# A change to a kernel

A Trainium2 kernel in raw Bass. Each change is traced through the code before it is run; then its result is given, and at the end why.

## The inputs

From the reference program:

~~~python
D_MODEL = 1024
BATCH = 1
SEQ = 512
DEPTH = 2
BLOCK = 128
RET_HEADS = 4
RET_DIM = 128
SB_HEADS = 8
SB_DIM = 64
DIFF_HEADS = 8
DIFF_DIM = 64
REL_BUCKETS = 32
REL_MAX_DIST = 128
D_FF = 2816
CONV_W = 3
ALPHA = (2 * DEPTH) ** 0.25
BETA = (8 * DEPTH) ** -0.25
LN_EPS = 1e-5
ROPE_BASE = 10000.0
RET_W = RET_HEADS * RET_DIM
SB_W = SB_HEADS * SB_DIM
EVEN_IN = 4 * RET_W + 3 * SB_W
EVEN_SPLITS = [RET_W, 2 * RET_W, 3 * RET_W, 4 * RET_W, 4 * RET_W + SB_W, 4 * RET_W + 2 * SB_W]
DIFF_W = DIFF_HEADS * 2 * DIFF_DIM
ODD_IN = 3 * DIFF_W
N_EVEN = (DEPTH + 1) // 2
N_ODD = DEPTH // 2
DEPTH_2 = 1
MEM_LEN = 256
EPS = 1e-6
SSD_INNER = 2 * D_MODEL
SSD_HEAD_DIM = 64
SSD_HEADS = SSD_INNER // SSD_HEAD_DIM
SSD_GROUPS = 4
SSD_HPG = SSD_HEADS // SSD_GROUPS
SSD_STATE = 128
SSD_CONV = 5
SSD_CHUNK = 128
SSD_XBC = SSD_INNER + 2 * SSD_GROUPS * SSD_STATE
ATTN_HEAD_DIM = 64
ATTN_Q_HEADS = D_MODEL // ATTN_HEAD_DIM
ATTN_KV_HEADS = 4
ATTN_WINDOW = 128
ATTN_BLOCK = 128
def setup_inputs(seed=0):
    out = dict(first_inputs(seed))
    for name, value in second_inputs(seed + 1).items():
        if name != "x":
            out[name + "_2"] = value
    return out
def setup_inputs(seed=0):
    import zlib
    import numpy as np
    out = dict(_drawn_inputs(seed))
    spreads = {}
    factors = {'lam_q1': 8.0,
     'lam_q2': 2.918,
     'lam_k2': 4.496,
     'subln_g': 8.0,
     'conv_b': 4.76,
     'norm_mix_g_2': 3.53,
     'conv_b_2': 3.3,
     'ssd_norm_g_2': 5.574,
     'attn_sink_2': 64.0,
     'norm_xattn_g_2': 8.0,
     'norm_mem_g_2': 8.0,
     'norm_ffn_g_2': 4.266,
     'norm_final_g_2': 8.058,
     'd_skip_2': 8.0}
    for name, (base, spread) in spreads.items():
        noise = np.random.default_rng([zlib.crc32(name.encode()), seed]).standard_normal(out[name].shape)
        drawn = base * np.exp(spread * noise) if base else spread * noise
        out[name] = __import__('jax').numpy.asarray(drawn.astype(out[name].dtype))
    for name, factor in factors.items():
        out[name] = (out[name] * factor).astype(out[name].dtype)
    return out
~~~

## The kernel

This version passes the check below. Parts that the changes do not touch are left out, as marked.

~~~python
import math
from contextlib import ExitStack
import numpy as np
import concourse.bass as bass
from concourse import mybir
F32 = mybir.dt.float32
F32R = mybir.dt.float32r
ALU = mybir.AluOpType
ACT = mybir.ActivationFunctionType
AX_X = mybir.AxisListType.X
ds = bass.ds
P = 128
S = 512
CH = S // P
D = 1024
KD = D // P
FF = 2816
KF = FF // P
# ... lines 19 to 25 left out
RING = 4
BLK = 8
# ... lines 28 to 38 left out
UB, TB = {}, {}
_u = _t = 0
for _name, _tiles, _blocks in STAGES:
    UB[_name], TB[_name] = _u, _t
# ... lines 43 to 57 left out
CONST = {}
# ... lines 59 to 63 left out
XH, XL = 0, 8
BIG = 16
RES = 60
TMP = 68
N_SLOTS = 76
HALF = 256
# ... lines 70 to 74 left out
        first = n.start if isinstance(n, slice) else n
        for start, count, tensor in self.regions:
# ... lines 77 to 80 left out
    def at(self, first, offset, lo=0, hi=S):
# ... lines 82 to 85 left out
class Units:
    def __init__(self, base, i=0, per=0):
        self.base, self.i, self.per = base, i, per
    def __add__(self, k):
        return Units(self.base + k, self.i, self.per)
    @property
    def slot(self):
        return self.base % RING
    @property
    def count(self):
        return self.i * self.per + self.base
    @property
    def in_slot(self):
        return self.i * (self.per // RING) + self.base // RING
class Spare:
    def __init__(self, bank, n):
        self.bank, self.in_bank = bank, n
class PsBank:
    def __init__(self, ps, b):
        self.ps, self.b = ps, b
# ... lines 106 to 108 left out
class Tiles:
    def __init__(self, base, i=0, per=0):
        self.base, self.i, self.per = base, i, per
    def __add__(self, k):
        return Tiles(self.base + k, self.i, self.per)
    @property
    def bank(self):
        return self.base % 2
    @property
    def in_bank(self):
        return self.i * (self.per // 2) + self.base // 2
def ffn_stage_numbers(stage):
    return {"up0": 0, "down0": 0, "up1": 1, "down1": 1, "ffn_in": 2, "ffn_out": 2}[stage]
def build(nc, dram, out):
    ctx = ExitStack()
    with ctx:
        base = (nc.sbuf_base + 63) // 64 * 64
        ctx.enter_context(nc.sbuf_tensor("arena_room", [P, N_SLOTS * S + 16], F32))
        def place(name, first, n, dtype):
            return first, n, nc.alloc_sbuf_tensor_at(name, [P, n, S], dtype, offset=base + first * S * 4)
        A = Slots(place("big", BIG, RES - BIG, F32), place("res_tmp", RES, N_SLOTS - RES, F32))
        AR = Slots(place("x_split", XH, BIG, F32R), place("big_r", BIG, RES - BIG, F32R))
        w_raw = ctx.enter_context(nc.sbuf_tensor("w_raw", [P, RING, BLK * P], F32))
        w_hi = ctx.enter_context(nc.sbuf_tensor("w_hi", [P, RING, BLK * P], F32R))
        w_lo = ctx.enter_context(nc.sbuf_tensor("w_lo", [P, RING, BLK * P], F32R))
        par = ctx.enter_context(nc.sbuf_tensor("par", [P, N_PAR], F32))
        const = ctx.enter_context(nc.sbuf_tensor("const", [P, N_CONST], F32))
        small = ctx.enter_context(nc.sbuf_tensor("small", [P, 128], F32))
        acc = [ctx.enter_context(nc.psum_tensor(f"acc{b}", [P, S], F32)) for b in range(2)]
        ps = ctx.enter_context(nc.psum_tensor("ps", [P, 6, S], F32))
        ident = const[:, CONST["ident"]:CONST["ident"] + P]
# ... lines 140 to 147 left out
        def sem(name):
            return ctx.enter_context(nc.semaphore(name))
        landed = [sem(f"w_landed{i}") for i in range(RING)]
        hi_done, lo_done, units_used = sem("w_hi_done"), sem("w_lo_done"), sem("w_units_used")
        acc += [PsBank(ps, b) for b in (2, 3)]
        acc_free = [sem(f"acc_free{b}") for b in range(4)]
# ... lines 154 to 200 left out
        def ev(name):
            name = SHARED.get(name, (name, 0))[0]
            if name not in s:
                s[name] = sem(name)
            return s[name]
        def nth(name, n):
            return n + SHARED[name][1]
        def table_of_exp_and_ln(act):
            act.add_instruction(mybir.InstLoadActFuncSet(
                name=nc.get_next_instruction_name(), act_func_set_id=6, engine=mybir.EngineType.Activation))
# ... lines 211 to 219 left out
        def load_unit(sp, u, wait=True):
            if wait:
                sp.wait_ge(lo_done, (u + (-RING)).count + 1)
            n = u.count
            src = dram["stream"][n] if isinstance(n, int) else dram["stream"][ds(n, 1)].rearrange("a p n -> p (a n)")
            sp.dma_start(w_raw[:, u.slot], src).then_inc(landed[u.slot], 16)
        def split_hi(act, u):
            if isinstance(u.count, int) and u.count >= N_UNITS:
                return
            act.wait_ge(landed[u.slot], 16 * (u.in_slot + 1))
            if u.base >= RING:
                act.wait_ge(units_used, (u + (-RING)).count + 1)
            act.activation(w_hi[:, u.slot], w_raw[:, u.slot], ACT.Copy).then_inc(hi_done, 1)
        def split_lo(dve, u):
            if isinstance(u.count, int) and u.count >= N_UNITS:
                return
            dve.wait_ge(hi_done, u.count + 1)
            dve.tensor_tensor(w_lo[:, u.slot], w_raw[:, u.slot], w_hi[:, u.slot].bitcast(F32),
                              ALU.subtract).then_inc(lo_done, 1)
        def product_tile(pe, u, t, hi, lo, blocks=(8,), n=S, ready=None):
            pe.wait_ge(acc_free[t.bank], t.in_bank + 1)
            a, k, total = acc[t.bank], 0, sum(blocks)
            parts = [slice(at, at + HALF) for at in range(0, n, HALF)]
            for m in blocks:
                pe.wait_ge(lo_done, u.count + 1)
                for b in range(m):
                    if ready is not None:
                        pe.wait_ge(ev(ready[0]), ready[1] + k + 1)
                    wh = w_hi[:, u.slot, b * P:(b + 1) * P]
                    wl = w_lo[:, u.slot, b * P:(b + 1) * P]
                    for w, x in ((wh, hi), (wh, lo), (wl, hi)):
                        for h in parts:
                            mm = pe.matmul(a[:, h], w, AR[:, x + k, h], start=(k == 0 and w is wh and x == hi and h.start == 0),
                                           stop=(k == total - 1 and w is wl), skip_group_check=True)
# ... lines 254 to 259 stand in the diff
            if isinstance(i, int) and 4 * i + j < 4:
                return Tiles(TB[stage] + j) if j < 2 else Spare(j, HEAD[stage])
            return Tiles(TB[stage] + j - 2, i, 4)
        def half_tile(pe, u, t, hi, lo, blocks, h, start=True, free=True, done=False, tail=False,
                      ready=None, between=()):
            if free:
                pe.wait_ge(acc_free[t.bank], t.in_bank + 1)
            a, k, total = acc[t.bank], 0, sum(blocks)
            cols = slice(HALF * h, HALF * h + HALF)
            for n, m in enumerate(blocks):
                pe.wait_ge(lo_done, u.count + 1)
                for b in range(m):
                    if ready is not None:
                        pe.wait_ge(ev(ready[0]), ready[1] + k + 1)
                    wh = w_hi[:, u.slot, b * P:(b + 1) * P]
                    wl = w_lo[:, u.slot, b * P:(b + 1) * P]
                    for w, x in ((wh, hi), (wh, lo), (wl, hi)):
                        mm = pe.matmul(a[:, cols], w, AR[:, x + k, cols], start=(start and k == 0 and w is wh and x == hi),
                                       stop=(k == total - 1 and w is wl), skip_group_check=True)
                    k += 1
                if done:
                    mm.then_inc(units_used, 1)
# ... lines 282 to 289 left out
        def tail_pe(pe, stage, hi, lo, blocks, c):
            r, per = TAIL[stage], len(blocks)
            norm = [lambda e: ln_sum_pe(e, c, 0, stage), lambda e: ln_var_pe(e, c, 0)]
            for h in range(2):
                for n in range(KD - r, KD):
                    between = norm[n - (KD - r):][:1] if per == 1 else norm
                    half_tile(pe, Units(UB[stage] + per * n), tail_tile(stage, n, h), hi, lo, blocks, h,
                              done=(h == 1), tail=True, between=between if h == 1 else ())
        def head_pe(pe, stage, hi, lo, ready, c, before):
            norm = [lambda e: ln_sum_pe(e, c, 1, before), lambda e: ln_var_pe(e, c, 1)]
            for h in range(2):
                for j in range(4):
                    half_tile(pe, Units(UB[stage] + j), tile_of(stage, j), hi, lo, (8,), h, start=(h == 0), free=(h == 0),
                              done=(h == 1), ready=None if j else (ready[0], ready[1] + KD * h),
                              between=norm[j:j + 1] if h == 0 else ())
            with pe.Fori(1, dict((a, b) for a, b, _ in STAGES)[stage] // 4) as i:
                for j in range(4):
                    product_tile(pe, Units(UB[stage] + j, i, 4), tile_of(stage, j, i), hi, lo)
        def linear_pe(pe, stage, hi, lo, blocks=(8,), n=S, ready=None):
# ... lines 309 to 319 left out
        def tile_done(eng, u, units=1):
            eng.wait_ge(units_used, u.count + units)
        def evacuated(eng, t):
            eng.wait_ge(acc_free[t.bank], t.in_bank + 2)
        def stage_evacuated(eng, stage):
            tiles = dict((a, b) for a, b, _ in STAGES)[stage] - 2 * (stage in HEAD)
            for k in (2, 1):
                evacuated(eng, Tiles(TB[stage] + tiles - k))
# ... lines 328 to 367 left out
        def ln_lo_dve(dve, c, h, b, k):
            dve.wait_ge(ev("x_hi"), KD * (LN_HALF[c] + h) + KD + k + 1)
            dve.scalar_tensor_tensor(AR[:, XL + k, half(h)], A[:, RES + k, half(h)], col(b, k),
                                     AR[:, XH + k, half(h)].bitcast(F32), ALU.add, ALU.subtract).then_inc(ev("x_lo"), 1)
# ... lines 372 to 391 left out
        def tail_dve(dve, stage, c, g, b):
# ... lines 393 to 401 left out
            def out_half(n, h):
# ... lines 403 to 407 left out
                dve.scalar_tensor_tensor(x, x, ALPHA, acc[t.bank][:, half(h)], ALU.mult, ALU.add).then_inc(acc_free[t.bank], 1)
# ... lines 409 to 463 left out
        def input_act(act):
            for k in range(KD):
                act.wait_ge(ev("x_t"), nth("x_t", k + 1))
                act.activation(AR[:, XH + k], ps[:, k % 6], ACT.Copy).then_inc(ev("x_hi"), 1)
# ... lines 468 to 482 left out
        def even_in_pe(pe):
            def body(i, ready=None):
                for j in range(4):
                    product_tile(pe, Units(UB["even_in"] + j, i, 4), Tiles(TB["even_in"] + j, i, 4), XH, XL,
                                 ready=None if j else ready)
# ... lines 488 to 491 left out
        def even_in_act(act):
            def rotary(i):
                for j in range(4):
# ... lines 495 to 500 left out
                    act.activation(x[64:P], acc[t.bank][0:64], ACT.Copy).then_inc(ev("rot_swap"), 1)
# ... lines 502 to 505 left out
            def rest(first, n, func, scale=1.0):
                def body(i):
                    for j in range(4):
# ... lines 509 to 511 left out
                        act.activation(A.at(BIG, 4 * i + (first + j)), acc[t.bank][:], func,
                                       scale=scale).then_inc(acc_free[t.bank], 1)
# ... lines 514 to 519 left out
        def even_in_dve(dve):
            dve.wait_ge(ev("tables_in"), 16)
            for n in range(8):
# ... lines 523 to 526 left out
                dve.tensor_tensor(y, acc[t.bank][:], A[:, COS], ALU.mult).then_inc(acc_free[t.bank], 1)
# ... lines 528 to 548 left out
        def even_vt_act(act):
            for n, v in enumerate(V_TILES):
                act.wait_ge(ev("ev_vt"), nth("ev_vt", n + 1))
                act.activation(A[:, v], ps[:, n % 6], ACT.Copy).then_inc(ev("ev_vtok"), 1)
# ... lines 553 to 592 left out
        def ret_act(act):
            table_of_exp_and_ln(act)
            act.wait_ge(ev("bias_out"), 16)
            for pair in PAIRS:
# ... lines 597 to 600 left out
                for h in pair:
# ... lines 602 to 604 left out
                    act.activation(o(h), acc[h % 2][:], ACT.Copy).then_inc(ev("ret_o_sb"), 1)
# ... lines 606 to 615 left out
                for h in pair:
                    act.wait_ge(ev("ret_y"), h + 1)
                    act.activation(AR[:, YH + h], o(h), ACT.Copy).then_inc(ev("y_hi"), 1)
# ... lines 619 to 653 left out
        def sb_pe(pe):
# ... lines 655 to 665 left out
            def sums(h):
                pe.wait_ge(ev("sb_sp"), h + 1)
                for c in range(CH):
                    for e in range(c, CH):
                        n = LEN[e]
                        at = OFF[c] + LEN[c] - n
                        mm = pe.matmul(packed(h)[:, at:at + n], tri if e == c else negones,
                                       sb_work(h)[:, OFF[e]:OFF[e] + n], start=False, stop=True,
                                       skip_group_check=True)
                mm.then_inc(ev("sb_arg"), 1)
            def values(h):
                pe.wait_ge(ev("sb_a"), h + 1)
                if h % 2 == 0:
                    if h >= 4:
                        pe.wait_ge(ev("y_lo"), RET_H + h // 2 - 1)
                    else:
                        pe.wait_ge(ev("ret_o_sb"), RET_H)
                r = sb_half(h)
                for c in range(CH):
                    mm = pe.matmul(acc[h // 2 % 2][r, c * P:S],
                                   A[:, SV + h // 2, c * P + 64 * (h % 2):c * P + 64 * (h % 2) + 64],
                                   sb_work(h)[:, OFF[c]:OFF[c] + LEN[c]], start=(c == 0), stop=(c == 3),
                                   skip_group_check=True)
                mm.then_inc(ev("sb_o"), 1)
# ... lines 690 to 697 left out
        def sb_act(act):
# ... lines 699 to 715 left out
            def result(t):
                act.wait_ge(ev("sb_o"), 2 * t + 2)
                act.activation(AR[:, YH + 4 + t], acc[t % 2][:], ACT.Copy).then_inc(ev("y_hi"), 1)
# ... lines 719 to 725 left out
        def sb_dve(dve):
# ... lines 727 to 742 left out
            def result(t):
                dve.wait_ge(ev("y_hi"), RET_H + t + 1)
                dve.tensor_tensor(AR[:, YL + 4 + t], acc[t % 2][:], AR[:, YH + 4 + t].bitcast(F32),
                                  ALU.subtract).then_inc(ev("y_lo"), 1)
# ... lines 747 to 768 left out
        def mixer_out_dve(dve, stage, c, g, b):
            for n in range(KD - TAIL[stage]):
# ... lines 771 to 774 left out
                dve.scalar_tensor_tensor(A[:, RES + n], A[:, RES + n], ALPHA, acc[t.bank][:],
                                         ALU.mult, ALU.add).then_inc(acc_free[t.bank], 1)
# ... lines 777 to 785 left out
        def conv_up_act(act, stage):
            f = ffn_stage_numbers(stage)
            def body(i):
                for q in range(2):
                    up, gate, act_gate, prod = pair_work(q)
# ... lines 791 to 800 left out
                    act.activation(act_gate, gate, ACT.Silu).then_inc(ev("silu"), 1)
                    act.wait_ge(ev("prod"), n + 1)
                    act.activation(AR.at(GH, 2 * i + q), prod, ACT.Copy).then_inc(ev("g_hi"), 1)
# ... lines 804 to 806 left out
        def conv_up_dve(dve, stage):
            f = ffn_stage_numbers(stage)
            def body(i):
                for q in range(2):
                    up, gate, act_gate, prod = pair_work(q)
                    for m, x in ((0, up), (1, gate)):
# ... lines 813 to 821 left out
                        dve.scalar_tensor_tensor(x[:, 2:S], a[:, 0:S - 2], col(f"cw{f}", tile), x[:, 2:S],
                                                 ALU.mult, ALU.add).then_inc(acc_free[t.bank], 1)
# ... lines 824 to 835 left out
        def down_pe(pe, stage):
            f = ffn_stage_numbers(stage)
            for j in range(KD - TAIL.get(stage, 0)):
                product_tile(pe, Units(UB[stage] + 3 * j), Tiles(TB[stage] + j), GH, GL, DOWN,
                             ready=None if j else ("g_lo", KF * f))
# ... lines 841 to 846 left out
        def down_act(act, stage, c=None, b=None):
# ... lines 848 to 870 left out
        def down_dve(dve, stage, c=None, g=None, b=None):
# ... lines 872 to 874 left out
            for n in range(KD - TAIL.get(stage, 0)):
# ... lines 876 to 884 left out
                dve.scalar_tensor_tensor(x, x, ALPHA if c is not None else 1.0, acc[t.bank][:],
                                         ALU.mult, ALU.add).then_inc(acc_free[t.bank], 1)
# ... lines 887 to 913 left out
        def bias_act(act):
            act.wait_ge(ev("const_in"), 32)
            act.wait_ge(ev("bias_row"), 1)
            act.activation(two_slots(BIAS_ROW, slice(0, 8)).rearrange("p (b n) -> p b n", b=2), ps[0:8, 0:2, 0:320],
                           ACT.Copy).then_inc(ev("bias_row_sb"), 1)
# ... lines 919 to 935 left out
        def copy_tiles_act(act, stage, first, n, base, scale=1.0):
            def body(i):
                for j in range(4):
# ... lines 939 to 941 left out
                    act.activation(A.at(base, 4 * i + (first + j)), acc[t.bank][:], ACT.Copy,
                                   scale=scale).then_inc(acc_free[t.bank], 1)
# ... lines 944 to 972 left out
        def d_stat(it, k, n=1):
# ... lines 974 to 979 left out
        def diff_pe(pe):
            def scores(it):
                h, qt = divmod(it, CH)
# ... lines 983 to 992 left out
            def turn(it):
                pe.wait_ge(ev("d_w"), it + 1)
                if it >= 2:
                    pe.wait_ge(ev("d_wt"), it - 1)
                for c in range(it % CH + 1):
                    mm = pe.transpose(ps[:, 4 + it % 2, c * P:(c + 1) * P], d_soft(it, 0)[:, c * P:(c + 1) * P],
                                      ident)
                mm.then_inc(ev("d_t"), 1)
            def values(h, c):
                pe.wait_ge(ev("d_wt"), CH * (h + 1))
                if h >= 2 and c == 0:
                    pe.wait_ge(ev("d_rstd"), h - 1)
                mm = pe.matmul(acc[h % 2][:, c * P:S], A[:, DV + h, c * P:(c + 1) * P],
                               A[:, TMP + 4 * (h % 2) + c, c * P:S], start=(c == 0), stop=(c == 3))
                if c == 3:
                    mm.then_inc(ev("d_o"), 1)
# ... lines 1009 to 1023 left out
        def diff_act(act):
# ... lines 1025 to 1031 left out
            def turned(it):
                h, qt = divmod(it, CH)
                act.wait_ge(ev("d_t"), it + 1)
                if qt == 0 and h >= 2:
                    act.wait_ge(ev("d_o"), h - 1)
                act.activation(A[:, TMP + 4 * (h % 2):TMP + 4 * (h % 2) + qt + 1, qt * P:(qt + 1) * P],
                               ps[:, 4 + it % 2, 0:P * (qt + 1)].rearrange("p (c n) -> p c n", n=P),
                               ACT.Copy).then_inc(ev("d_wt"), 1)
# ... lines 1040 to 1050 left out
            def y_hi(h):
                act.wait_ge(ev("d_y"), h + 1)
                act.activation(AR[:, DYH + h], A[:, DQ + h], ACT.Copy).then_inc(ev("y_hi"), 1)
# ... lines 1054 to 1065 left out
        def diff_dve(dve):
            def biased(it):
                h, qt = divmod(it, CH)
# ... lines 1069 to 1078 left out
            def combine(it):
                nk = P * (it % CH + 1)
                e0, e1 = d_soft(it, 0)[:, 0:nk], d_soft(it, 1)[:, 0:nk]
                dve.wait_ge(ev("d_exp"), 2 * (it + 1))
                dve.reciprocal(d_stat(it, 6, 2), d_stat(it, 4, 2)).then_inc(ev("d_recip"), 1)
                dve.wait_ge(ev("d_recip"), it + 1)
                dve.tensor_scalar(e0, e0, d_stat(it, 6), None, ALU.mult).then_inc(ev("d_w0"), 1)
                dve.tensor_tensor(d_stat(it, 7), d_stat(it, 7), NEG_LAM, ALU.mult).then_inc(ev("d_coef"), 1)
                dve.wait_ge(ev("d_w0"), it + 1)
                dve.wait_ge(ev("d_coef"), it + 1)
                dve.scalar_tensor_tensor(e0, e1, d_stat(it, 7), e0, ALU.mult, ALU.add).then_inc(ev("d_w"), 1)
# ... lines 1090 to 1134 left out
        def rms_hi_act(act, c, k):
            act.wait_ge(ev("rms_h"), KD * c + k + 1)
            act.activation(AR[:, XH + k], A[:, TMP + k], ACT.Copy).then_inc(ev("h_hi"), 1)
# ... lines 1138 to 1207 left out
        def mem_hi_act(act):
            act.wait_ge(ev("resid_x"), 4 * KD)
            for k in range(KD):
                act.wait_ge(ev("mem_n"), nth("mem_n", k + 1))
                act.activation(mem_r(MEM_H, k), mem_a(MEM_N, k), ACT.Copy).then_inc(ev("mem_hi"), 1)
# ... lines 1213 to 1224 left out
        def kv_pe(pe, n):
            u, t = Units(UB["xkv"] + n), Tiles(TB["xkv"] + n)
            pe.wait_ge(acc_free[t.bank], t.in_bank + 1)
            pe.wait_ge(lo_done, u.count + 1)
            pe.wait_ge(ev("mem_lo"), nth("mem_lo", KD))
            for k in range(KD):
                wh = w_hi[:, u.slot, k * P:(k + 1) * P]
                wl = w_lo[:, u.slot, k * P:(k + 1) * P]
# ... lines 1233 to 1235 left out
            mm.then_inc(units_used, 1)
        def kv_act(act, n):
            u, t = Units(UB["xkv"] + n), Tiles(TB["xkv"] + n)
            tile_done(act, u)
            act.activation(mem_a(MEM_KV, n), acc[t.bank][:, 0:MEM], ACT.Copy).then_inc(acc_free[t.bank], 1)
# ... lines 1241 to 1356 left out
        def conv5_dve(dve, t, count, m, x):
            a = acc[t.bank]
            dve.wait_ge(ev("c5_now"), count + 1)
            for n, j in enumerate((0, 1, 3, 4)):
# ... lines 1361 to 1363 left out
                if n < 3:
                    ins.then_inc(ev("c5_tap"), 1)
                    dve.wait_ge(ev("c5_tap"), 3 * count + n + 1)
                else:
                    ins.then_inc(acc_free[t.bank], 1)
        def bcdt_act(act):
# ... lines 1370 to 1406 left out
            for k in range(2):
                h, g = slice(32 * k, 32 * k + 32), slice(32 - 32 * k, 64 - 32 * k)
                act.activation(tab[:, 1, :, g], tab_t[:, 0, :, h], ACT.Copy).then_inc(ev("s_tab1"), 1)
        def bcdt_dve(dve):
# ... lines 1411 to 1416 left out
            dve.tensor_scalar(e, a, par[r, PAR["dtb"]:PAR["dtb"] + 1], 0.0, ALU.add,
                              ALU.max).then_inc(acc_free[t.bank], 1)
# ... lines 1419 to 1427 left out
            def running_sums(c):
                dve.tensor_tensor_scan(rows[0:32, FORE[c]:FORE[c] + LEN[c]], A[0:32, ONE_ROWS, 0:LEN[c]],
                                       A[0:32, DA, c * P:S], 0.0, ALU.mult, ALU.add).then_inc(ev("s_rows"), 1)
# ... lines 1431 to 1480 left out
        def ssd_pe(pe):
            def heads(f, j, first=False):
# ... lines 1483 to 1489 left out
                for c in range(CH):
                    pe.wait_ge(ev("s_w"), 8 * f + (2 * c + 3))
                    for b in range(2):
                        pe.matmul(o(b, c * P, S), x(b, c), fore(f, b, c), start=(c == 0), stop=False,
                                  skip_group_check=True)
                    for b in range(2):
                        pe.matmul(o(b, 0, LENB[c]), x(b, c), back(f, b, c),
                                  start=False, stop=(c == 3), skip_group_check=True).then_inc(ev("s_pv"), 1)
# ... lines 1498 to 1530 left out
            product_tile(pe, Units(UB["br_ssd"]), Tiles(TB["br_ssd"]), XH, XL)
            heads(SSD_TILES - 1, 3)
            square_sum(GROUPS - 1)
        def ssd_act(act):
# ... lines 1535 to 1540 left out
            def rstd(g):
                act.wait_ge(ev("s_vsum"), g + 1)
                act.activation(ps[:, 5], ps[:, 5], ACT.Ln, bias=col("eps", 1), scale=1.0 / S).then_inc(ev("s_vlog"), 1)
                act.wait_ge(ev("s_vlog"), g + 1)
                act.activation(ps[:, 5], ps[:, 5], ACT.Exp, scale=-0.5).then_inc(ev("s_vrstd"), 1)
            def highs(g):
                for k in range(4):
                    act.wait_ge(ev("s_bc"), 2 * CH)
                    act.wait_ge(ev("s_vn"), 4 * g + (k + 1))
                    act.activation(AR.at(VH, 4 * g + k), A.at(VL, 4 * g + k), ACT.Copy).then_inc(ev("s_vhi"), 1)
# ... lines 1551 to 1559 left out
            def group(g, first=False):
                for j in range(4):
                    f = 4 * g + j
                    ux, tx = Units(UB["ssd"] + 8 * g + 2 * j), Tiles(TB["ssd"] + 8 * g + 2 * j)
                    if j == 2 and g < GROUPS - 1:
                        act.activation(A[:, BG], A[:, BT + g + 1], ACT.Copy).then_inc(ev("s_bg"), 1)
# ... lines 1566 to 1576 left out
                    act.activation(A[:, VH + f], acc[(tx + 1).bank][:], ACT.Silu).then_inc(acc_free[(tx + 1).bank], 1)
# ... lines 1578 to 1587 left out
                    act.activation(A[:, XTOK + j % 2], ps[:, 2], ACT.Copy).then_inc(ev("s_xtok"), 1)
# ... lines 1589 to 1597 left out
            act.activation(A[:, BG], A[:, BT], ACT.Copy).then_inc(ev("s_bg"), 1)
# ... lines 1599 to 1604 left out
        def ssd_dve(dve):
# ... lines 1606 to 1634 left out
            def lows(g):
                for k in range(4):
# ... lines 1637 to 1640 left out
                    dve.tensor_tensor(AR.at(VL, f), A.at(VL, f), AR.at(VH, f).bitcast(F32),
# ... lines 1642 to 1671 left out
                    if j == 2 and not first:
                        scaled(g - 1)
                    if j == 3 and g > 2:
                        lows(g - 1)
                    times_cb(f, 2)
            for g in range(GROUPS):
                group(g, g == 0)
            times_cb(SSD_TILES - 1, 3)
            out(SSD_TILES - 1, 3)
            scaled(GROUPS - 1)
            lows(GROUPS - 1)
        MIX = 48
        def br_ssd_pe(pe):
            gated_pe(pe, "br_ssd", VH, VL, (8, 8), ("s_vlo", 0))
        def gated_pe(pe, stage, hi, lo, blocks, ready):
# ... lines 1687 to 1693 stand in the diff
            if not first:
                act.wait_ge(ev("s_pv"), 2 * CH * (SSD_TILES + 1))
            per = 1 + len(blocks)
            def body(i):
                for j in range(4):
                    u, t = Units(UB[stage] + per * j, i, 4 * per), Tiles(TB[stage] + 2 * j, i, 8)
                    tile_done(act, u)
                    if 4 * i + j >= 2:
                        evacuated(act, t + (-3))
                        if first:
                            act.wait_ge(ev("mixed"), 4 * i + j - 1)
                    act.activation(A[:, TMP + j % 2], acc[t.bank][:], ACT.Sigmoid).then_inc(acc_free[t.bank], 1)
                    split_hi(act, u + RING)
                    for m in range(1, per):
# ... lines 1708 to 1710 left out
        def gated_dve(dve, stage, first, blocks):
            per = 1 + len(blocks)
            def body(i):
                for j in range(4):
# ... lines 1715 to 1722 left out
                    if first:
                        dve.tensor_tensor(g, g, acc[(t + 1).bank][:], ALU.mult).then_inc(acc_free[(t + 1).bank], 1)
                        evacuated(dve, t + 1)
                        dve.tensor_tensor(m, m, g, ALU.add).then_inc(ev("mixed"), 1)
                    else:
                        dve.tensor_tensor(m, g, acc[(t + 1).bank][:], ALU.mult).then_inc(acc_free[(t + 1).bank], 1)
# ... lines 1729 to 1731 left out
        WQ, WK, WV, WOH, WOL, W_SOFT = BIG, BIG + 8, BIG + 10, BIG + 12, BIG + 20, BIG + 28
        COS2, SIN2, BAND = 56, 57, 58
        N_Q = 8
        def qkv_pe(pe):
            linear_pe(pe, "qkv", XH, XL)
        def qkv_act(act):
            stage_evacuated(act, "br_ssd")
            def rotated(n):
                u, t = Units(UB["qkv"] + n), Tiles(TB["qkv"] + n)
                tile_done(act, u)
                if n >= 2:
                    act.wait_ge(ev("q_rot"), n - 1)
                x = A[:, TMP + n % 2]
                for r in range(0, P, 64):
                    act.activation(x[r:r + 32], acc[t.bank][r + 32:r + 64], ACT.Copy)
                    ins = act.activation(x[r + 32:r + 64], acc[t.bank][r:r + 32], ACT.Copy)
                ins.then_inc(ev("q_swap"), 1)
# ... lines 1749 to 1754 stand in the diff
                act.activation(A[:, WQ + n], acc[t.bank][:], ACT.Copy).then_inc(acc_free[t.bank], 1)
                split_hi(act, u + RING)
        def qkv_dve(dve):
            dve.wait_ge(ev("tables_in"), 32)
            for n in range(10):
                u, t = Units(UB["qkv"] + n), Tiles(TB["qkv"] + n)
                dve.wait_ge(ev("q_swap"), n + 1)
                y, x = A[:, WQ + n], A[:, TMP + n % 2]
                dve.tensor_tensor(y, acc[t.bank][:], A[:, COS2], ALU.mult).then_inc(acc_free[t.bank], 1)
                dve.tensor_tensor(x, x, A[:, SIN2], ALU.mult).then_inc(ev("q_sin"), 1)
                dve.wait_ge(ev("q_sin"), n + 1)
                dve.tensor_tensor(y, y, x, ALU.add).then_inc(ev("q_rot"), 1)
                split_lo(dve, u + RING)
            for n in (10, 11):
                split_lo(dve, Units(UB["qkv"] + n + RING))
        def transpose_pe(pe, tiles, chunks, done, copied):
            for n, v in enumerate(tiles):
                if n >= 6:
                    pe.wait_ge(ev(copied), nth(copied, n - 5))
                for c in range(chunks):
                    mm = pe.transpose(ps[:, n % 6, c * P:(c + 1) * P], A[:, v, c * P:(c + 1) * P], ident)
                mm.then_inc(ev(done), 1)
        def transpose_act(act, tiles, chunks, done, copied):
            for n, v in enumerate(tiles):
                act.wait_ge(ev(done), nth(done, n + 1))
                act.activation(A[:, v, 0:chunks * P], ps[:, n % 6, 0:chunks * P], ACT.Copy).then_inc(ev(copied), 1)
        def win_keys(qt):
# ... lines 1782 to 1807 stand in the diff
                    mm = pe.matmul(ps[:, 2 * (it % 2) + b, 0:n * P], A[r, WQ + f, qt * P:(qt + 1) * P],
                                   A[r, WK + f // 4, first * P:(first + n) * P], start=True, stop=True)
                mm.then_inc(ev("w_s"), 1)
            def turn(it):
                first, n = win_keys(it % CH)
# ... lines 1813 to 1821 stand in the diff
                if f >= 2 and c == 0:
                    pe.wait_ge(ev("wo_lo"), nth("wo_lo", f - 1))
                for b in range(2):
                    lo, hi = P * max(0, c - 1), P * min(CH, c + 2)
                    v = A[:, WV + f // 4, c * P + 64 * b:c * P + 64 * b + 64]
                    mm = pe.matmul(acc[f % 2][64 * b:64 * b + 64, lo:hi], v, A[:, w_turned(f, b) + c, lo:hi],
                                   start=(c == 0), stop=(c == 3), skip_group_check=True)
                if c == 3:
# ... lines 1830 to 1845 stand in the diff
                for b in range(2):
                    x = w_soft(it, b)[:, 0:n]
                    act.activation(x, x, ACT.Exp, bias=w_stat(it, 2 + b), scale=-1.0,
                                   accum_out=w_stat(it, 4 + b)).then_inc(ev("w_exp"), 1)
                act.wait_ge(ev("w_neg"), 2 * it + 3)
                act.activation(w_stat(it, 6, 2), w_stat(it, 0, 2), ACT.Exp).then_inc(ev("w_exp"), 1)
            def turned(it):
                f, qt = divmod(it, CH)
                first, n = win_keys(qt)
# ... lines 1855 to 1875 stand in the diff
            dve.wait_ge(ev("w_neg"), 1)
            def masked(it):
                f, qt = divmod(it, CH)
# ... lines 1879 to 1886 stand in the diff
                                             w_stat(it, b)).then_inc(ev("w_max"), 1)
                dve.wait_ge(ev("w_max"), nth("w_max", 2 * (it + 1)))
                dve.tensor_tensor(w_stat(it, 2, 2), w_stat(it, 0, 2), NEG_SINK[:, 2 * f:2 * f + 2],
                                  ALU.min).then_inc(ev("w_neg"), 1)
                dve.wait_ge(ev("w_neg"), 2 * it + 2)
# ... lines 1892 to 1917 stand in the diff
        MH, ML = BIG, BIG + 8
        def mix_pe(pe):
            linear_pe(pe, "mix_out", MH, ML, ready=("m_lo", nth("m_lo", 0)))
        def mix_act(act):
            for k in range(KD):
                act.wait_ge(ev("mixed"), k + 1)
                act.activation(AR[:, MH + k], A[:, MIX + k], ACT.Copy).then_inc(ev("m_hi"), 1)
            residual_act(act, "mix_out", 1, "xattn_g")
        def mix_dve(dve):
            for k in range(KD):
                dve.wait_ge(ev("m_hi"), nth("m_hi", k + 1))
                dve.tensor_tensor(AR[:, ML + k], A[:, MIX + k], AR[:, MH + k].bitcast(F32),
                                  ALU.subtract).then_inc(ev("m_lo"), 1)
            dve.wait_ge(ev("x_back"), 16)
            residual_dve(dve, "mix_out", 1, "xattn_g")
        RSTD = TMP + 6
        def residual_act(act, stage, c, g):
            for n in range(KD):
                split_hi(act, Units(UB[stage] + n + RING))
                evacuated(act, Tiles(TB[stage] + n))
                act.activation(AR[:, XH + n], A[:, RES + n], ACT.Identity, bias=0.0,
                               scale=col(g, n)).then_inc(ev("h_hi"), 1)
                square(act, c, RES, n)
        def residual_dve(dve, stage, c, g):
            for n in range(KD):
# ... lines 1943 to 1945 left out
                dve.tensor_tensor(x, x, acc[t.bank][:], ALU.add).then_inc(acc_free[t.bank], 1)
# ... lines 1947 to 1949 left out
                dve.scalar_tensor_tensor(AR[:, XL + n], x, col(g, n), AR[:, XH + n].bitcast(F32), ALU.mult,
                                         ALU.subtract).then_inc(ev("h_lo"), 1)
                add_square(dve, c, n)
        def factors_act(act, c):
            table_of_exp_and_ln(act)
# ... lines 1955 to 1972 left out
        def xattn_pe(pe):
            def scores(it):
                h, qt = divmod(it, CH)
# ... lines 1976 to 1985 left out
            def turn(it):
                pe.wait_ge(ev("x_p"), it + 1)
                if it >= 2:
                    pe.wait_ge(ev("x_wt"), nth("x_wt", it - 1))
                for c in range(MC):
                    mm = pe.transpose(ps[:, 4 + it % 2, c * P:(c + 1) * P],
                                      A[:, X_SOFT + it % 3, c * P:(c + 1) * P], ident)
                mm.then_inc(ev("x_pt"), 1)
            def values(h, step):
                pe.wait_ge(ev("x_wt"), nth("x_wt", CH * (h + 1)))
                k, c = divmod(step, MC)
                if h >= 1 and c == 0:
                    pe.wait_ge(ev("xo_lo"), nth("xo_lo", XD * (h - 1) + k + 1))
                mm = pe.matmul(ps[:, 2 + k], A[:, XV + XD * h + k, c * P:(c + 1) * P],
                               A[:, X_TURN + 2 * (h % 2) + c], start=(c == 0), stop=(c == MC - 1))
                if c == MC - 1:
                    mm.then_inc(ev("x_o"), 1)
            for j in range(X_STEPS):
                if j < KD:
                    product_tile(pe, Units(UB["xq"] + j), Tiles(TB["xq"] + j), XH, XL,
                                 ready=None if j else ("h_lo", nth("h_lo", 1 * KD)))
# ... lines 2007 to 2019 left out
        def xattn_act(act):
# ... lines 2021 to 2026 left out
            def turned(it):
                h, qt = divmod(it, CH)
                act.wait_ge(ev("x_pt"), nth("x_pt", it + 1))
                if qt == 0 and h >= 2:
                    act.wait_ge(ev("x_o"), nth("x_o", XD * (h - 1)))
                t = X_TURN + 2 * (h % 2)
                act.activation(A[:, t:t + MC, qt * P:(qt + 1) * P],
                               ps[:, 4 + it % 2, 0:MEM].rearrange("p (c n) -> p c n", n=P),
                               ACT.Copy).then_inc(ev("x_wt"), 1)
            def result(h, k):
                n = XD * h + k
                act.wait_ge(ev("x_o"), nth("x_o", n + 1))
                act.activation(AR[:, XOH + n], ps[:, 2 + k], ACT.Copy).then_inc(ev("xo_hi"), 1)
# ... lines 2040 to 2054 left out
        def xattn_dve(dve):
# ... lines 2056 to 2068 left out
            def result(h, k):
                n = XD * h + k
                dve.wait_ge(ev("xo_hi"), nth("xo_hi", n + 1))
                dve.tensor_tensor(AR[:, XOL + n], ps[:, 2 + k], AR[:, XOH + n].bitcast(F32),
                                  ALU.subtract).then_inc(ev("xo_lo"), 1)
            def query(j):
                u, t = Units(UB["xq"] + j), Tiles(TB["xq"] + j)
                tile_done(dve, u)
                dve.scalar_tensor_tensor(A[:, XQ + j], acc[t.bank][:], 0.0625, A[:, RSTD], ALU.mult,
                                         ALU.mult).then_inc(acc_free[t.bank], 1)
# ... lines 2079 to 2094 left out
        def ffn_pe(pe):
            def body(i, ready=None):
                for j in range(4):
                    product_tile(pe, Units(UB["ffn_in"] + j, i, 4), Tiles(TB["ffn_in"] + j, i, 4), XH, XL,
                                 ready=None if j else ready)
# ... lines 2100 to 2104 left out
        def ffn_act(act):
            def body(i):
                for q in range(2):
                    gate, _, _, prod = pair_work(q)
# ... lines 2109 to 2111 left out
                    act.activation(gate, gate, ACT.Silu).then_inc(ev("silu"), 1)
                    split_hi(act, u + (1 + RING))
                    act.wait_ge(ev("prod"), 44 + 2 * i + q + 1)
                    act.activation(AR.at(GH, 2 * i + q), prod, ACT.Copy).then_inc(ev("g_hi"), 1)
            factors_act(act, 2)
            repeat(act, 11, body)
        def ffn_dve(dve):
            def body(i):
                for q in range(2):
                    gate, up, _, prod = pair_work(q)
# ... lines 2122 to 2124 left out
                    dve.tensor_tensor(gate, acc[t.bank][:], A[:, RSTD], ALU.mult).then_inc(acc_free[t.bank], 1)
                    split_lo(dve, u + RING)
                    tile_done(dve, u + 1)
                    dve.tensor_tensor(up, acc[(t + 1).bank][:], A[:, RSTD], ALU.mult).then_inc(acc_free[(t + 1).bank], 1)
# ... lines 2129 to 2131 left out
                    dve.tensor_tensor(prod, gate, up, ALU.mult).then_inc(ev("prod"), 1)
# ... lines 2133 to 2178 left out
        def _(sp):
            at = CONST["ident"]
            sp.dma_start(ident, dram["const"][:, at:at + P]).then_inc(ev("x_in0"), 16)
# ... lines 2182 to 2199 left out
        def _(pool):
            pool.dma_start(two_slots(ONEHOT, slice(0, 33)), dram["onehot"]).then_inc(ev("onehot_in"), 16)
# ... lines 2202 to 2226 left out
            pool.wait_ge(ev("wo_lo"), nth("wo_lo", N_Q))
# ... lines 2228 to 2241 left out
        def _(dve):
            for b in range(4):
                dve.memset(small[:, 2 + b:3 + b], 0.0).then_inc(acc_free[b], 1)
# ... lines 2245 to 2266 left out
def stream_arrays(x):
# ... lines 2268 to 2278 left out
    def with_gates(gate, branch, blocks):
        gate, branch = unit_stack(gate, (8,)), unit_stack(branch, blocks)
# ... lines 2281 to 2292 left out
def par_array(x):
# ... lines 2294 to 2310 left out
    turned = lambda v: np.concatenate([v[..., 2048:], v[..., :2048]], -1)
# ... lines 2312 to 2385 left out
~~~

## The check

Each version is built for the chip and then run in the instruction-level simulator with its race detector on. The run must end, and the outputs must be finite and agree with the reference within bounds. A version can fail by a data race, a semaphore race, a deadlock, NaN or inf, wrong values, a read of memory that it has not written, or a refusal by the build. The simulator fills memory that was never written with NaN and refuses most reads of bytes that still belong to an earlier tile.

## Change 1, to the kernel above

~~~diff
--- before.py
+++ after.py
@@ -254,6 +254,22 @@
                     k += 1
                 mm.then_inc(units_used, 1)
                 u = u + 1
+        def product_part(pe, u, t, hi, lo, ks, ready=None):
+            if ks[0] == 0:
+                pe.wait_ge(acc_free[t.bank], t.in_bank + 1)
+                pe.wait_ge(lo_done, u.count + 1)
+            for k in ks:
+                if ready is not None:
+                    pe.wait_ge(ev(ready[0]), ready[1] + k + 1)
+                wh = w_hi[:, u.slot, k * P:(k + 1) * P]
+                wl = w_lo[:, u.slot, k * P:(k + 1) * P]
+                for w, x in ((wh, hi), (wh, lo), (wl, hi)):
+                    for h in (slice(0, HALF), slice(HALF, S)):
+                        mm = pe.matmul(acc[t.bank][:, h], w, AR[:, x + k, h],
+                                       start=(k == 0 and w is wh and x == hi and h.start == 0),
+                                       stop=(k == KD - 1 and w is wl), skip_group_check=True)
+            if ks[-1] == KD - 1:
+                mm.then_inc(units_used, 1)
         def tile_of(stage, j, i=0):
             if stage not in HEAD:
                 return Tiles(TB[stage] + j, i, 4)
@@ -1687,7 +1703,7 @@
             per = 1 + len(blocks)
             for j in range(KD):
                 u, t = Units(UB[stage] + per * j), Tiles(TB[stage] + 2 * j)
-                if j or stage != "br_ssd":
+                if j:
                     product_tile(pe, u, t, XH, XL)
                 product_tile(pe, u + 1, t + 1, hi, lo, blocks, ready=None if j else ready)
         def gated_act(act, stage, first, blocks):
@@ -1749,6 +1765,7 @@
                 split_hi(act, u + RING)
             for n in range(10):
                 rotated(n)
+            table_of_exp_and_ln(act)
             for n in (10, 11):
                 u, t = Units(UB["qkv"] + n), Tiles(TB["qkv"] + n)
                 tile_done(act, u)
@@ -1782,26 +1799,26 @@
             first = max(0, qt - 1)
             return first, min(CH - 1, qt + 1) - first + 1
         def w_stat(it, k, n=1):
-            c = 48 + 8 * (it % 2) + k
+            c = 48 + 8 * (it % 3) + k
             return small[:, c:c + n]
         def w_soft(it, b):
-            n = 2 * (it % 3) + b
+            n = 2 * (it % 4) + b
             if n < 4:
                 return A[:, W_SOFT:W_SOFT + 3].rearrange("p b n -> p (b n)")[:, 3 * P * n:3 * P * (n + 1)]
-            return A[:, W_SOFT + 3 if n == 4 else BAND + 1]
+            return A[:, (W_SOFT + 3, BAND + 1, WOH + 7, WOL + 7)[n - 4]]
+        def w_diag(it, b):
+            n = 2 * (it % 2) + b
+            return A[:, SIN2, P * n:P * (n + 1)]
         def w_turned(f, b):
             return RES + 8 * (f % 2) + 4 * b
         W_ITEMS = N_Q * CH
         def win_pe(pe):
-            stage_evacuated(pe, "qkv")
-            transpose_pe(pe, (WV, WV + 1), CH, "wv_t", "wv_tok")
             def scores(it):
                 f, qt = divmod(it, CH)
                 first, n = win_keys(qt)
                 if it >= 2:
                     pe.wait_ge(ev("w_max"), nth("w_max", 2 * (it - 1)))
                 else:
-                    pe.wait_ge(ev("wv_tok"), nth("wv_tok", 2))
                     pe.wait_ge(ev("q_rot"), 10)
                 for b in range(2):
                     r = slice(64 * b, 64 * b + 64)
@@ -1813,9 +1830,12 @@
                 pe.wait_ge(ev("w_p"), 2 * (it + 1))
                 if it >= 1:
                     pe.wait_ge(ev("w_wt"), nth("w_wt", 2 * it))
+                else:
+                    pe.wait_ge(ev("wv_tok"), nth("wv_tok", 2))
                 for b in range(2):
                     for c in range(n):
-                        mm = pe.transpose(ps[:, 4 + b, c * P:(c + 1) * P], w_soft(it, b)[:, c * P:(c + 1) * P], ident)
+                        mm = pe.matmul(ps[:, 4 + b, c * P:(c + 1) * P], w_soft(it, b)[:, c * P:(c + 1) * P],
+                                       w_diag(it, b), start=True, stop=True, skip_group_check=True)
                 mm.then_inc(ev("w_t"), 1)
             def values(f, c):
                 pe.wait_ge(ev("w_wt"), nth("w_wt", 8 * (f + 1)))
@@ -1830,16 +1850,31 @@
                     mm.then_inc(ev("w_o"), 1)
             scores(0)
             scores(1)
-            for it in range(W_ITEMS + CH):
+            stage_evacuated(pe, "qkv")
+            for n in range(2):
+                for c in range(CH):
+                    mm = pe.transpose(ps[:, 4 + n, c * P:(c + 1) * P], A[:, WV + n, c * P:(c + 1) * P], ident)
+                mm.then_inc(ev("wv_t"), 1)
+            for it in range(W_ITEMS + 1):
                 if it + 2 < W_ITEMS:
                     scores(it + 2)
-                if it < W_ITEMS:
-                    turn(it)
-                if it >= CH:
-                    values(it // CH - 1, it % CH)
+                if it >= 7:
+                    values((it - 7) // CH, (it - 7) % CH)
+                if it >= 2:
+                    turn(it - 2)
+            values(N_Q - 2, 2)
+            values(N_Q - 2, 3)
+            turn(W_ITEMS - 1)
+            pe.wait_ge(ev("wo_lo"), nth("wo_lo", N_Q - 1))
+            gate = Units(UB["br_attn"]), Tiles(TB["br_attn"]), XH, XL
+            product_part(pe, *gate, (0, 1, 2, 3))
+            for c in range(CH):
+                values(N_Q - 1, c)
+            product_part(pe, *gate, (4, 5, 6, 7))
         def win_act(act):
-            transpose_act(act, (WV, WV + 1), CH, "wv_t", "wv_tok")
-            table_of_exp_and_ln(act)
+            for n in range(2):
+                act.wait_ge(ev("wv_t"), nth("wv_t", n + 1))
+                act.activation(A[:, WV + n], ps[:, 4 + n], ACT.Copy).then_inc(ev("wv_tok"), 1)
             def softmax(it):
                 n = P * win_keys(it % CH)[1]
                 act.wait_ge(ev("w_neg"), 2 * it + 2)
@@ -1855,21 +1890,23 @@
                 act.wait_ge(ev("w_t"), nth("w_t", it + 1))
                 if qt == 0 and f >= 2:
                     act.wait_ge(ev("w_o"), nth("w_o", f - 1))
-                for b in range(2):
-                    t = w_turned(f, b) + first
-                    act.activation(A[:, t:t + n, qt * P:(qt + 1) * P],
-                                   ps[:, 4 + b, 0:n * P].rearrange("p (c n) -> p c n", n=P),
-                                   ACT.Copy).then_inc(ev("w_wt"), 1)
+                t = w_turned(f, 0)
+                act.activation(A[:, t:t + 8, qt * P:(qt + 1) * P].rearrange("p (b c) n -> p b c n", b=2)[:, :, first:first + n],
+                               ps[:, 4:6, 0:n * P].rearrange("p b (c n) -> p b c n", n=P),
+                               ACT.Copy).then_inc(ev("w_wt"), 2)
             def result(f):
                 act.wait_ge(ev("w_o"), nth("w_o", f + 1))
                 act.activation(AR[:, WOH + f], acc[f % 2][:], ACT.Copy).then_inc(ev("wo_hi"), 1)
-            for it in range(W_ITEMS + 6):
+            for it in range(W_ITEMS + 2):
                 if it < W_ITEMS:
                     softmax(it)
-                if 1 <= it <= W_ITEMS:
-                    turned(it - 1)
-                if it >= 9 and it % CH == 1:
+                if it >= 3:
+                    turned(it - 3)
+                if it >= 11 and it % CH == 3:
                     result(it // CH - 2)
+            result(N_Q - 2)
+            turned(W_ITEMS - 1)
+            result(N_Q - 1)
         NEG_SINK = small[:, 80:96]
         def win_dve(dve):
             dve.tensor_scalar(NEG_SINK, par[:, PAR["sink"]:PAR["sink"] + 16], -1.0, None, ALU.mult).then_inc(ev("w_neg"), 1)
@@ -1879,8 +1916,8 @@
                 first, n = win_keys(qt)
                 at = P if qt == 0 else 0
                 dve.wait_ge(ev("w_s"), nth("w_s", it + 1))
-                if it >= 3:
-                    dve.wait_ge(ev("w_t"), nth("w_t", it - 2))
+                if it >= 4:
+                    dve.wait_ge(ev("w_t"), nth("w_t", it - 3))
                 for b in range(2):
                     dve.tensor_tensor_reduce(w_soft(it, b)[:, 0:n * P], ps[:, 2 * (it % 2) + b, 0:n * P],
                                              A[:, BAND, at:at + n * P], -0.125, 3e38, ALU.add, ALU.min,
@@ -1892,26 +1929,28 @@
                 s2 = par[:, PAR["sink"] + 2 * f:PAR["sink"] + 2 * f + 2]
                 dve.tensor_tensor(w_stat(it, 0, 2), s2, w_stat(it, 2, 2), ALU.add).then_inc(ev("w_neg"), 1)
             def combine(it):
-                n = P * win_keys(it % CH)[1]
                 dve.wait_ge(ev("w_exp"), 3 * (it + 1))
                 dve.tensor_tensor(w_stat(it, 4, 2), w_stat(it, 4, 2), w_stat(it, 6, 2), ALU.add).then_inc(ev("w_z"), 1)
                 dve.wait_ge(ev("w_z"), nth("w_z", it + 1))
                 dve.reciprocal(w_stat(it, 6, 2), w_stat(it, 4, 2)).then_inc(ev("w_recip"), 1)
                 dve.wait_ge(ev("w_recip"), nth("w_recip", it + 1))
+                if it >= 2:
+                    dve.wait_ge(ev("w_t"), nth("w_t", it - 1))
                 for b in range(2):
-                    x = w_soft(it, b)[:, 0:n]
-                    dve.tensor_scalar(x, x, w_stat(it, 6 + b), None, ALU.mult).then_inc(ev("w_p"), 1)
+                    dve.tensor_scalar(w_diag(it, b), ident, w_stat(it, 6 + b), None, ALU.mult).then_inc(ev("w_p"), 1)
             def result(f):
                 dve.wait_ge(ev("wo_hi"), nth("wo_hi", f + 1))
                 dve.tensor_tensor(AR[:, WOL + f], acc[f % 2][:], AR[:, WOH + f].bitcast(F32),
                                   ALU.subtract).then_inc(ev("wo_lo"), 1)
-            for it in range(W_ITEMS + 7):
+            for it in range(W_ITEMS + 2):
                 if it < W_ITEMS:
                     masked(it)
-                if 1 <= it <= W_ITEMS:
-                    combine(it - 1)
-                if it >= 10 and it % CH == 2:
-                    result(it // CH - 2)
+                if it >= 2:
+                    combine(it - 2)
+                if it >= 12 and it % CH == 0:
+                    result(it // CH - 3)
+            result(N_Q - 2)
+            result(N_Q - 1)
         def br_attn_pe(pe):
             pe.wait_ge(ev("wo_lo"), nth("wo_lo", N_Q))
             gated_pe(pe, "br_attn", WOH, WOL, (8,), ("wo_lo", nth("wo_lo", 0)))
~~~

### Trace

1. Hunks in order.
 - `product_part`: new PE helper on `w_hi`/`w_lo`, `AR`, `acc[t.bank]`, `acc_free`, `lo_done`, `units_used`.
 - `gated_pe`: j=0 gate tile now skipped for both stages.
 - `qkv_act`: table load moved ahead of V tiles 10 and 11.
 - `w_stat` modulo 3; `w_soft` modulo 4, adding slots WOH+7 and WOL+7; new `w_diag` in slot SIN2.
 - `win_pe`: evacuation wait and V transposes moved behind `scores(0)`, `scores(1)`, into ps 4 and 5; `turn` becomes a matmul; skew changed; gate tile split round `values(7)`.
 - `win_act`: V copies from ps 4 and 5; one copy per `turned` with `then_inc(..., 2)`; skew 3.
 - `win_dve`: soft wait at it>=4; `combine` writes diagonals; skew 2.

2. Space. `w_soft` n=0..3 occupies 4*384=1536 columns, the three slots 44..46. n=4 is slot 47, n=5 is 59, n=6 is WOH+7=16+19=35, n=7 is WOL+7=43. `w_diag` fills 4*128=512 columns of slot 57. `w_stat` reaches 48+16+7=71, below `NEG_SINK` at 80. No overlap among them.

3. Are 35, 43 and 57 free? Q and K/V use 16..27, and MIX 48..55. WOH+7 and WOL+7 are written only by `result(7)`. The PE runs `turn(31)` before `values(7,3)`, and `w_o`=8 lets ACT write WOH+7. The Trainium skill (TensorE page) states that matmuls complete in program order, so soft(31) has been read. DVE writes WOL+7 after `wo_hi`=8. Slot 57 is last read by the SIN2 multiply on DVE, followed by `wait_ge(ev("q_sin"), n + 1)`. That closes. The br_ssd operands in this area were consumed before DVE evacuated br_ssd.

4. Does the matmul equal the old transpose of a scaled tile? Stationary is soft[q,k], moving is diag[q,q'], so the output is soft[q',k]*recip[q'] at [k,q']. All are F32, 128 by 128, within one bank. `tensor_scalar(w_diag, ident, recip)` writes all 128 columns, zeros off the diagonal. Every piece has start=True and its own columns, and nothing accumulates in banks 4 and 5. Values match.

5. Soft reuse. `masked(it)` overwrites soft(it-4); it waits `w_t` = it-3, which is `turn(it-4)`. At it=4 that is 1, `turn(0)`. `turn` reads what ACT exponentiated: `combine` waits `w_exp` 3(it+1) before it raises `w_p`, so the PE is behind both exps.

6. Diagonal reuse. `combine(it)` waits `w_t` it-1, `turn(it-2)`, same parity. At it=2 it waits 1. Closed. The multiply reads recip after the `w_recip` wait, so the same-engine read-after-write is guarded.

7. Stat reuse. `masked(3)` writes group 0 in DVE trip 3; `combine(0)` ran in trip 2 after `w_exp`=3, so ACT has finished reading it. ACT's new accumulators wait for `w_neg` 2it+2, raised by DVE after `combine(it-3)`. Closed.

8. The single copy: output is slots t..t+7 viewed as b=2, c=4, cut to first:first+n; input is ps[:,4:6,0:n*P]. Both are [128,2,n,128]. t is 60 or 68, so the last slot is 67 or 75, inside the second region. The advanced-details page of the Trainium skill says that trn2 may read several PSUM banks in one instruction. Is an increment of 2 allowed? The Trainium skill speaks of compute semaphores going by 1, but does not say whether an add of 2 is refused. The waits use 2*it and 8*(f+1), all even, total 64; the count is right. A small build risk remains.

9. Banks 4 and 5. V transposes raise `wv_t` 1 and 2, ACT copies back in place, and `turn(0)` waits `wv_tok`=2. Later `turn(it)` waits `w_wt` 2*it, i.e. `turned(it-1)`. No PE write meets the ACT read. `scores(0)` and `scores(1)` need Q and K only: `q_rot`=10 covers tiles 0..9. They write ps 0..3, while the qkv tiles 10 and 11 are in `acc`. V itself is guarded by `stage_evacuated(pe, "qkv")` before the transposes.

10. Deadlock, first trips. PE trip 0 issues `scores(2)` after `masked(0)`; trip 1 `scores(3)`; trip 2 `scores(4)`, then `turn(0)`, needing DVE trip 2's `combine(0)`. DVE trip 2 needs `scores(2)` and ACT `softmax(0)`, both available. ACT trip 3 does `turned(0)`. DVE trip 4 needs `turn(0)` from PE trip 2. PE trip 7 does `values(0,0)`, needing `w_wt`=8, `turned(3)` in ACT trip 6, fed by `turn(3)` in PE trip 5. No cycle.

11. Middle trip, f=2. `values(2,0)` is PE trip 15 and needs `wo_lo`=1. `values(0,3)` is PE trip 10, ACT `result(0)` trip 11, DVE `result(0)` trip 12. `turned(8)`, ACT trip 11, needs `w_o`=1, from PE trip 10. Good.

12. Tail. PE trip 32 does `values(6,1)` and `turn(30)`, then `values(6,2)`, `values(6,3)`, `turn(31)`. ACT results 0..5 fall on trips 11..31; trip 33 does `turned(30)`, then `result(6)`, `turned(31)`, `result(7)`. DVE results 0..5 fall on trips 12..32, `combine(31)` on trip 33 waiting `w_t`=30, then 6 and 7. `turn(31)` needs `w_p`=64 and `w_wt`=62, both reached. The PE then waits `wo_lo`=7, needing `w_o`=7, already raised. All results occur once.

13. Gate tile. Weights: `split_lo(..., qkv n=8 + RING)` produced br_attn unit 0 before win. `acc_free` is not raised inside win, so the ordinary count holds. `units_used` rises once, on k=7, and the skipped `if j:` tile is replaced exactly once; br_ssd's is in `ssd_pe`. The first matmul clears the whole bank, so the second half at k=0 overwrites.

14. Which bank is the gate tile in? `values(7)` uses acc[1] with start at c=0, in the middle of the gate's group. With the gate in acc[0] the groups are disjoint, and `wo_lo`=7 shows that `result(6)` has left acc[0]. In acc[1] the start would clear the gate's bits and spoil it. `TB["br_attn"]` comes from `STAGES`, whose lines are left out, so its parity cannot be formed. The wait on exactly N_Q-1 fits bank 0 only.

15. Gate consumer: ACT writes Sigmoid to TMP (68 or 69), which `values(7)` reads. ACT waits `tile_done`, raised by k=7, after `values(7)` on the PE. Closed. ACT reads acc[1] in `result(7)` while PE writes acc[0]: different banks, given step 14. The pool's later work waits `wo_lo`=8, as before.

16. Table load before tiles 10 and 11: these use Copy, which the Trainium skill's ScalarE page places in every set. Exp follows with the set active.

17. Weighing: no fault follows from the printed lines. The riskiest access is the gate accumulation round `values(7)`, closed by `pe.wait_ge(ev("wo_lo"), nth("wo_lo", N_Q - 1))` if the tile is in bank 0; next comes the increment of 2. The forecast is a pass, with wrong values as the main alternative.

Verdict before the run: it passes the check (chance of passing: 83 in 100).

### Result

The version passed the check. It also gave the right result on a Trainium2 chip.

## Why change 1 passed

A near version failed with a data race:

~~~text
RaceCondition: Single-core race (core 0)
WRITE(big_r_52) without proper synchronization with prior op READ(big_49) which is PE instruction #14882, but this WRITE is only synchronized with PE instructions through #14880.
Prior Instruction I-10802 :  PE Matmult out=[dt.float32@ps_set+2176:[[3072, 128], [1, 128]]] in=[dt.float32@big_49_set+9472:[[22528, 128], [1, 128]], dt.float32@big_49_set+9856:[[22528, 128], [1, 128]]] start_tensor_calc=True stop_tensor_calc=True tile_size=(128, 128) tile_position=(0, 0) 
[cut]
~~~

From that version to this one:

~~~diff
--- before.py
+++ after.py
@@ -1809,5 +1809,5 @@
         def w_diag(it, b):
             n = 2 * (it % 2) + b
-            return A[:, WOH + 6, P * n:P * (n + 1)]
+            return A[:, SIN2, P * n:P * (n + 1)]
         def w_turned(f, b):
             return RES + 8 * (f % 2) + 4 * b
~~~

The delicate point is where the `w_diag` operand lives while the last `turn` runs. In its tail the PE issues `values(N_Q - 2, 3)`, which raises `w_o` to 7, and only then `turn(W_ITEMS - 1)`; the gate tile and `values(7)` follow. ACT's `result(N_Q - 2)` waits for `w_o` at 7 alone and writes `AR[:, WOH + f]` with f=6, slot 34. Nothing orders that write behind `turn(31)`.

The near version kept the diagonals in `WOH + 6`. Its message fits this. The PE read at offset 9472 in rows of 22528 elements is 18·512+256, so slot 34, column 256: the b=0 diagonal of an odd item. The other operand, 9856, is slot 35, column 128: `w_soft` with it%4=3, c=1. The output, 2176, is bank 4, column 128. Synchronization ends at #14880, likely the last matmul of `values(6, 3)`, and #14882 is the second of `turn(31)`. The writer is likely `result(6)`, as the message does not name its instruction.

Here `return A[:, SIN2, P * n:P * (n + 1)]` uses slot 57, whose last earlier read ends before `q_rot`. Slots 35 and 43 still hold soft tiles, but `result(7)` needs `w_o` at 8, raised after `turn(31)`, and the TensorE page of the Trainium skill has matmuls complete in program order. The rule comes from the code and the message.

The trace in hindsight. The forecast was right. Step 3 decided it: slot 57 is dead, and `turn(31)` precedes `values(7,3)`; step 12 gives the tail order.

Step 3 is false in "written only by `result(7)`": `masked(it)` with it%4=3 also writes slots 35 and 43 as soft tiles. Step 5 covers that reuse, so the conclusion stands.

Step 14 rested on the left-out `STAGES`; the pass supports its guess that the gate tile is in bank 0. Step 8's doubt is settled: the build accepted the increment of 2, and the chip run gave the right result.

To carry over. When scratch is placed in a slot that a later result overwrites, check that the semaphore count the writer waits for is raised after the last read of the scratch, especially in a hand-ordered tail such as `values(6, 3)` then `turn(31)`.
